# A change to a kernel

A Trainium2 kernel in raw Bass. Each change is traced through the code before it is run; then its result is given, and at the end why.

## The inputs

From the reference program:

~~~python
D_MODEL = 1024
BATCH = 1
SEQ = 256
DEPTH = 1
ATTN_HEAD_DIM = 64
ATTN_HEADS = D_MODEL // ATTN_HEAD_DIM
ATTN_KV_HEADS = ATTN_HEADS // 4
ATTN_GROUP = ATTN_HEADS // ATTN_KV_HEADS
WINDOW = 128
MLSTM_HEADS = 8
MLSTM_V_DIM = D_MODEL // MLSTM_HEADS
MLSTM_QK_DIM = MLSTM_V_DIM // 2
MLSTM_CHUNK = 64
CONV_WIDTH = 4
GATE_SOFTCAP = 15.0
D_FF = ((8 * D_MODEL // 3 + 127) // 128) * 128
FFN_RESIDUAL_WEIGHT = 0.5
NORM_EPS = 1e-6
SZ_AQ = ATTN_HEADS * ATTN_HEAD_DIM
SZ_AK = ATTN_KV_HEADS * ATTN_HEAD_DIM
SZ_AV = ATTN_KV_HEADS * ATTN_HEAD_DIM
SZ_MQ = MLSTM_HEADS * MLSTM_QK_DIM
SZ_MK = MLSTM_HEADS * MLSTM_QK_DIM
SZ_MV = MLSTM_HEADS * MLSTM_V_DIM
SZ_MO = MLSTM_HEADS * MLSTM_V_DIM
SZ_MI = MLSTM_HEADS
SZ_MF = MLSTM_HEADS
SZ_GATES = 2 * D_MODEL
F_OFFSET = SPLIT_POINTS[7]
IN_WIDTH = SPLIT_POINTS[8] + SZ_GATES
MEM_TOKENS = 256
EPS = 1e-6
GLA_HEADS = 4
GLA_DK = 64
GLA_DV = 128
GLA_GATE_RANK = 16
GLA_GATE_NORM = 16.0
GLA_CHUNK = 64
MLA_HEADS = 8
MLA_V = 64
def setup_inputs(seed=0):
    out = dict(first_inputs(seed))
    for name, value in second_inputs(seed + 1).items():
        if name != "x":
            out[name + "_2"] = value
    return out
def setup_inputs(seed=0):
    import zlib
    import numpy as np
    out = dict(_drawn_inputs(seed))
    spreads = {}
    factors = {'attn_sinks': 7.427,
     'mlstm_head_norm': 2.941,
     'norm_mix_2': 3.087,
     'gla_gate_b_2': 2.87,
     'gla_out_norm_2': 7.546,
     'mla_q_a_norm_2': 8.0,
     'mla_kv_a_norm_2': 8.0,
     'mla_q_norm_2': 8.0,
     'mla_k_norm_2': 8.0,
     'norm_xa_2': 8.0,
     'norm_mem_2': 8.0,
     'xa_q_norm_2': 8.0,
     'xa_k_norm_2': 8.0,
     'norm_ffn_2': 13.47,
     'ffn_conv_b_2': 18.749}
    for name, (base, spread) in spreads.items():
        noise = np.random.default_rng([zlib.crc32(name.encode()), seed]).standard_normal(out[name].shape)
        drawn = base * np.exp(spread * noise) if base else spread * noise
        out[name] = __import__('jax').numpy.asarray(drawn.astype(out[name].dtype))
    for name, factor in factors.items():
        out[name] = (out[name] * factor).astype(out[name].dtype)
    return out
~~~

## The kernel

This version passes the check below. Parts that the changes do not touch are left out, as marked.

~~~python
import numpy as np
import concourse.bass as bass
from concourse import mybir
from contextlib import ExitStack
P = 128
T = 256
TB = T // P
D = 1024
DC = D // P
FF = 2816
FC = FF // P
FP = FC // 2
SLAB = 11 * 256
VEC_LOADS, SMALL_LOADS = 27, 12
GW = 256 + 16
EPS = 1e-6
NEG = -1.0e30
C_ID, C_ONE = 0, 128
# ... lines 19 to 21 left out
C_FOLD = 1361
C_ALL = 1393
V_FFN1, V_MIX, V_FFN2, V_FINAL, V_MIX2, V_XA, V_MEM, V_FFN3 = 0, 8, 16, 24, 32, 40, 48, 56
V_BQ, V_BK, V_BMQK, V_BMO, V_BG = 64, 72, 74, 82, 90
# ... lines 26 to 97 left out
def build(nc, A, consts, out):
    f32, f32r, i32 = mybir.dt.float32, mybir.dt.float32r, mybir.dt.int32
    ALU, ACT = mybir.AluOpType, mybir.ActivationFunctionType
    MUL, ADD, SUB, MAX, MIN = ALU.mult, ALU.add, ALU.subtract, ALU.max, ALU.min
    SLAB0, ACC0, SLABS = first_numbers()
    ctx = ExitStack()
    with ctx:
# ... lines 105 to 107 left out
        def S(name):
            name = SHARED.get(name, (name, 0))[0]
            if name not in sems:
                sems[name] = ctx.enter_context(nc.semaphore("s_" + name))
            return sems[name]
        def signal(name, count):
            return S(name), SHARED.get(name, (name, 0))[1] + count
        raw = sb("raw", [P, 2, SLAB])
        half = sb("half", [P, 16])
        wh = sb("wh", [P, 2, SLAB], f32r)
        wl = sb("wl", [P, 2, SLAB], f32r)
        rest = sb("rest", [P, 16])
        xT = sb("xT", [P, DC, T])
        xn = sb("xn", [P, DC, T])
        sq = sb("sq", [P, 4, 512])
        cst = sb("cst", [P, C_ALL])
# ... lines 124 to 142 left out
        vv = sb("vv", [P, 4])
# ... lines 144 to 157 left out
        kr = sb("kr", [P, T])
        kpt = sb("kpt", [P, TB, 32])
        ktmp = sb("ktmp", [P, TB, 32])
# ... lines 161 to 163 left out
        e2 = sb("e2", [P, TB])
# ... lines 165 to 167 left out
        pe2 = sb("pe2", [P, TB])
        pen = sb("pen", [P, TB])
        eq = sb("eq", [P, TB])
        ev64 = sb("ev64", [P, TB])
        e6 = sb("e6", [P, TB])
# ... lines 173 to 268 left out
        L = [ctx.enter_context(nc.psum_tensor(f"acc{i}", [P, 512], f32)) for i in range(2)]
        Q = [ctx.enter_context(nc.psum_tensor(f"part{i}", [P, 512], f32)) for i in range(6)]
        ident = cst[:, C_ID:C_ID + P]
        ones = cst[:, C_ONE:C_ONE + P]
# ... lines 273 to 279 left out
        def f(ap):
            return ap.bitcast(f32)
# ... lines 282 to 287 left out
        w0 = xn
        mtok = sq[:, :, :].rearrange("p a t -> p (a t)").rearrange("p (b f) -> p b f", b=TB)
        rows = nc.dram_tensor("rows", (1, 8 * T), f32, kind="Internal").ap()
        AT_T = ((Q[2],), (Q[0], Q[1]))
        def at_bank(u, h):
            bank = Q[h % 2] if u % 2 else Q[2 + h % 2]
            return bank[:, h // 2 * 256:h // 2 * 256 + (u % 2 + 1) * P]
        def at_turned(u, b):
            return probT1[:, b, :] if u % 2 else sq[:, 3, :]
        M_HEADS = ((0, 1, 2), (3, 4, 5), (6, 7))
# ... lines 298 to 303 stand in the diff
        xkl, xql = al[:, 0:4, :], al[:, 4:8, :]
        xpl = ah[:, :, :].rearrange("p (b h) t -> p b h t", b=TB)
        qd, ki, ke = gq, two_t(cum[:, :]), two_t(zg[:, :])
# ... lines 307 to 314 left out
        def loaded(eng, s, i=0):
            eng.wait_ge(*signal(f"raw{s % 2}", 16 * (s // 2 + 1) + 16 * i))
        def lo_ready(eng, s, i, half):
            eng.wait_ge(*signal("w_lo", 2 * s + half + 1 + 4 * i))
        def slab_used(eng, s, i=0, half=1):
            eng.wait_ge(*signal("w_used", 2 * s + half + 1 + 4 * i))
# ... lines 321 to 357 left out
        def split_hi(act, s, i=0, only=None):
# ... lines 359 to 364 left out
            if s in EXTRA:
# ... lines 366 to 369 left out
                ins.then_inc(S("w_hi"), 2)
                return
            nk, nw = shape_of(s)
            for half, (a, b) in enumerate(halves(nk)):
# ... lines 374 to 379 left out
                nc.scalar.activation(wh[:, slot, a * nw:b * nw], raw[:, slot, a * nw:b * nw],
                                     ACT.Copy).then_inc(S("w_hi"), 1)
        def split_lo(dve, s, i=0, only=None):
            if s >= SLABS:
                return
            slot = s % 2
            if s in EXTRA:
                dve.wait_ge(*signal("w_hi", 2 * s + 2))
                for (d, r), (h, _) in zip(parts(EXTRA[s], wl, slot), parts(EXTRA[s], wh, slot)):
                    ins = nc.vector.tensor_tensor(d, r, f(h), SUB)
                ins.then_inc(S("w_lo"), 2)
                return
            nk, nw = shape_of(s)
            for half, (a, b) in enumerate(halves(nk)):
                if only is not None and half != only:
                    continue
                dve.wait_ge(*signal("w_hi", 2 * s + half + 1 + 4 * i))
                nc.vector.tensor_tensor(wl[:, slot, a * nw:b * nw], raw[:, slot, a * nw:b * nw],
                                        f(wh[:, slot, a * nw:b * nw]), SUB).then_inc(S("w_lo"), 1)
        block = ctx.enter_context(nc.Block())
        @block.sync
        def _(sp):
            sp.dma_start(cst[:, 0:P], consts[:, 0:P]).then_inc(S("ident"), 16)
            xrows = A["x"][0].rearrange("(b p) c -> p b c", p=P)
            gate1 = A["ffn1_w_gate"][0].rearrange("(k p) c -> p k c", p=P)
            for j in range(4):
                c = slice(j * 256, (j + 1) * 256)
                if j == 3:
                    sp.dma_start(raw[:, 0, 1536:2048].rearrange("p (k c) -> p k c", k=2), gate1[:, 6:8, 0:256]).then_inc(S("raw0"), 16)
# ... lines 409 to 411 left out
            def load(s, i, src, kind=None):
                if s >= 2:
                    sp.wait_ge(*signal("w_lo", 2 * s - 2 + 4 * i))
# ... lines 415 to 423 left out
                sp.dma_start(d, src).then_inc(S(f"raw{s % 2}"), 16)
# ... lines 425 to 471 left out
            def feed_forward(up, down, gate_w, up_w, down_w, between=None):
# ... lines 473 to 475 left out
                if s0 == 0:
                    for half in range(2):
                        sp.dma_start(raw[:, 1, half * 1024:(half + 1) * 1024].rearrange("p (k c) -> p k c", k=4),
                                     u[:, 4 * half:4 * half + 4, 0:256]).then_inc(S("raw1" if half else "raw_second"), 16)
                    load(2, 0, g[:, :, 256:512])
                    sp.dma_start(cst[:, P:C_ALL], consts[:, P:C_ALL]).then_inc(S("consts"), 16)
# ... lines 482 to 487 left out
                def up_slabs(i):
                    for r, w in ((0, g), (1, u)):
                        sp.wait_ge(*signal("w_lo", 2 * (s0 + r) - 2 + 4 * i))
                        d = raw[:, (s0 + r) % 2, 0:2048].rearrange("p (k c) -> p k c", k=8)
                        sp.dma_start(d, w[:, :, bass.ds(i * 256, 256)]).then_inc(S(f"raw{(s0 + r) % 2}"), 16)
# ... lines 493 to 510 left out
            sp.wait_ge(*signal("w_lo", 2 * VALUES - 2))
            wide = raw[:, VALUES % 2, 0:8 * GW].rearrange("p (k c) -> p k c", k=8)
            sp.dma_start(wide[:, :, 0:256], win[:, :, I_AV:I_AV + 256]).then_inc(S(f"raw{VALUES % 2}"), 16)
# ... lines 514 to 562 left out
        def _(pe):
# ... lines 564 to 602 left out
                return lambda k: k % 2 == 0 and pe.wait_ge(*signal(st + "_hi", k // 2 + 1))
            def norm_sums(st):
                pe.wait_ge(*signal(st + "_hs", 1))
# ... lines 606 to 619 stand in the diff
                    mm(Q[0][:, 0:T], ones, sq[:, 0, 0:T], start=True, stop=False)
                    mm(Q[0][:, 0:T], ones, sq[:, 0, T:512], start=False, stop=True).then_inc(S("n8_ss"), 1)
                    return
                pe.wait_ge(*signal(st + "_hs", 1))
                mm(Q[0][:, 0:T], ones, sq[:, 0, 0:T], start=True, stop=True).then_inc(S(st + "_ss"), 1)
            def norm_spread(st):
                pe.wait_ge(*signal(st + "_rc", 1))
                last = 4 if st == "n5" else 2
                for n in range(last):
                    ins = mm(Q[0][:, n * P:(n + 1) * P], rcol[:, n:n + 1].broadcast_to([P, P]), ident,
                             start=n == 0, stop=n == last - 1, skip_group_check=True)
# ... lines 631 to 636 left out
            def product(s, i, nk, n, xh, xl, k0=0, first=True, last=True, tokens=False,
                        before=None, stacked=False, part=None, used=(1, 1), nw=256, c0=0, narrow=None, high=None, own=False, low_last=False, ahead=None):
                o, slot = L[n % 2], s % 2
                for half, (ka, kb) in enumerate(halves(nk)):
                    if part is not None and half != part:
                        continue
                    if low_last:
                        pe.wait_ge(*signal("w_hi", 2 * s + half + 1 + 4 * i))
# ... lines 645 to 647 left out
                    for sweep, k in [(sweep, k) for sweep in sweeps for k in range(ka, kb)]:
# ... lines 649 to 662 left out
                        for m in range(2):
                            dst = o[:, m * T:(m + 1) * T]
# ... lines 665 to 680 left out
                    if used[half]:
                        ins.then_inc(S("w_used"), used[half])
# ... lines 683 to 709 left out
            def last_columns(s, n):
                banks = (L[n % 2], Q[5])
                for r in range(2):
                    slot = (s + r) % 2
                    for half, (ka, kb) in enumerate(halves(11)):
# ... lines 715 to 718 left out
                        for k, m in order:
                            c, t = slice(k * 256, (k + 1) * 256), slice(m * P, (m + 1) * P)
                            xa, xb = hh[:, 11 * r + k, t], hl[:, 11 * r + k, t]
                            for q, (a, b) in enumerate(((xa, wh[:, slot, c]), (xb, wh[:, slot, c]), (xa, wl[:, slot, c]))):
                                ins = mm(banks[m][:, 0:T], a, b, start=r + k + q == 0, stop=r == 1 and k == 10 and q == 2,
                                         skip_group_check=True)
# ... lines 725 to 785 left out
            pe.wait_ge(*signal("ident", 16))
            pe.wait_ge(*signal("g1_in", 16))
            nc.tensor.transpose(Q[4][:, 0:8], g1raw[0:8, :], cst[0:8, C_ID:C_ID + 8]).then_inc(S("g1_ps"), 1)
# ... lines 789 to 894 left out
            def m_transposes():
                pe.wait_ge(*signal("m_y", 3))
                for j in range(4):
                    for c in range(2):
                        for b in range(TB):
                            o, h = (c * TB + b) * P, 2 * j + c
                            ins = nc.tensor.transpose(Q[j][:, o:o + P], mtok[:, b, h * P:(h + 1) * P], ident)
# ... lines 902 to 906 left out
            attention_projection(3)
            by_pairs("pm", "mo", bh, bl)
            by_pairs("wo", "mg", ch, cl)
# ... lines 910 to 930 stand in the diff
                acc_freed(pe, ACC0["w2"])
                pe.wait_ge(*signal("n5_gs", 1))
                for c in range(2):
                    ins = mm(Q[0][:, c * T:(c + 1) * T], w2g[:, c * P:(c + 1) * P], kr[:, :],
                             start=c == 0, stop=True, skip_group_check=True)
# ... lines 936 to 945 stand in the diff
            open_acc(n + 1)
            product(s + 1, 0, 8, n + 1, ah, al, before=latent_hook)
            norm_spread("n5")
# ... lines 949 to 952 left out
            for j in range(4):
                t, w = slice((j % 2) * P, (j % 2 + 1) * P), slice((j // 2) * 512, (j // 2 + 1) * 512)
                mm(Q[2 + j][:, :], cqh[:, 2, t], wh[:, s % 2, w], start=True, stop=False)
                mm(Q[2 + j][:, :], cql[:, 2, t], wh[:, s % 2, w], start=False, stop=False)
                ins = mm(Q[2 + j][:, :], cqh[:, 2, t], wl[:, s % 2, w], start=False, stop=True)
# ... lines 958 to 964 left out
            for j in range(4):
# ... lines 966 to 968 left out
                t, dst = slice((j % 2) * P, (j % 2 + 1) * P), L[(n + j) % 2][:, 0:384]
# ... lines 970 to 1141 left out
            def xq_turned(r):
                acc_freed(pe, ACC0["xq"] + r)
                pe.wait_ge(*signal("e6", 1))
# ... lines 1145 to 1166 left out
            def xa_outputs(pair):
                def term(v, x, first=False, last=False):
                    for c in range(2):
                        h = 2 * pair + c
                        for b in range(TB):
                            ins = mm(Q[pair][:, c * T:(c + 1) * T], v[:, b, h * P:(h + 1) * P], x[:, b, h, :],
                                     start=first and c + b == 0, stop=last and c + b == 2, skip_group_check=True)
# ... lines 1174 to 1184 left out
                    pe.wait_ge(*signal("xa_pl", 4))
                    ins = term(xvh, xpl, last=True)
                ins.then_inc(S("xa_pv"), 1)
# ... lines 1188 to 1194 stand in the diff
            open_acc(n)
            product(s, 0, 8, n, mo, mlo, tokens=True, before=at((4, lambda: xq_turned(1)), (4, lambda: xa_scores(0)), (6, lambda: xa_scores(1))))
            open_acc(n + 1)
            product(s + 1, 0, 8, n + 1, mo, mlo, tokens=True, before=at((3, lambda: xa_transposes(0)), (4, lambda: xa_transposes(1)), (6, lambda: xa_outputs(0))))
            s, n = SLAB0["xo"], ACC0["xo"]
            for part in range(2):
                for k in range(2):
                    if part == 0:
                        open_acc(n + k)
                    product(s, 0, 4, n + k, mh, ml, before=normed_input("xo") if k == 0 else None,
                            high=high_input("xo") if k == 0 else None, part=part,
                            used=(0, 1), nw=512, c0=k * 256, own=(part, k) == (0, 1))
                    if (part, k) == (0, 0):
# ... lines 1208 to 1213 left out
        def _(act):
# ... lines 1215 to 1234 left out
            def norm_root(st):
                if st == "n5":
                    act.wait_ge(*signal("n5_v", 1))
                    A_(root[:, 0:4], vv[:, 0:4], ACT.Sqrt).then_inc(S(st + "_sd"), 1)
                elif st in WIDE:
                    act.wait_ge(*signal(st + "_ss", 1))
                    A_(std[:, 0:T], Q[0][:, 0:T], ACT.Sqrt, bias=eps).then_inc(S(st + "_sd"), 1)
                else:
                    act.wait_ge(*signal(st + "_ss", 1))
# ... lines 1244 to 1302 left out
            def attention(st, units, prob, sinks=False):
                def exps(u):
                    for h in range(4):
                        act.wait_ge(*signal(st + "_mx", 4 * u + h + 1))
                        w = units[u] * P
                        A_(prob[:, u % 2, h, 0:w], prob[:, u % 2, h, 0:w], ACT.Exp, bias=rmx[:, u % 2, h:h + 1],
                           scale=-1.0, accum_out=rsm[:, u % 2, h:h + 1]).then_inc(S(st + "_ex"), 1)
# ... lines 1310 to 1324 left out
            def first_split(ka, kb, sem):
                A_(wh[:, 0, ka * 256:kb * 256], raw[:, 0, ka * 256:kb * 256], ACT.Copy).then_inc(S(sem), 1)
# ... lines 1327 to 1351 left out
            A_(wh[:, 1, 0:1024], raw[:, 1, 0:1024], ACT.Copy).then_inc(S("w_hi"), 1)
            split_hi(act, 1, only=1)
            for b in range(TB):
                if b:
                    act.wait_ge(*signal("x_sq", b))
                A_(stmp[:, :, :].rearrange("p a t -> p (a t)"), xraw[:, b, :], ACT.Square, scale=1.0 / 32,
                   accum_out=vv[:, b:b + 1]).then_inc(S("x_sq"), 1)
# ... lines 1359 to 1361 left out
            A_(root[:, 0:2], vv[:, 0:2], ACT.Sqrt, bias=vv[:, 2:3]).then_inc(S("n1_sd"), 1)
# ... lines 1363 to 1382 left out
            def sigmoid(m):
                name, v, dst, k = ("wmo", V_BMO, sigo, m - 8) if m < 12 else ("wg", V_BG, gate, m - 12)
# ... lines 1385 to 1447 left out
            for j in range(4):
                act.wait_ge(*signal("mo_y", j + 1))
                A_(pairs(bh, j), pairs(xn, j), ACT.Copy).then_inc(S("mo_hi"), 1)
# ... lines 1451 to 1457 left out
            def memory_hi(q):
                if q == 0:
                    act.wait_ge(*signal("mem_in", 16))
                    for b in range(TB):
                        if b:
                            act.wait_ge(*signal("mem_sq", b))
                        A_(stmp[:, :, :].rearrange("p a t -> p (a t)"), memrow[:, b, :], ACT.Square, scale=1.0 / 32,
                           accum_out=ms7[:, b:b + 1]).then_inc(S("mem_sq"), 1)
# ... lines 1466 to 1471 left out
            feed_forward("f2u", "f2d", "n3", part=lambda j: norm_part("n5", V_MIX2, from_accs("f2d"), j), between=memory_hi)
            s, n = SLAB0["w2"], ACC0["w2"]
            split_hi(act, s + 1, only=1)
# ... lines 1475 to 1477 left out
            A_(sq[:, 2, 0:T], L[n % 2][:, 0:T], ACT.Square, scale=P ** -0.5).then_inc(S("la_sq"), 1)
            split_hi(act, s + 2)
            act.wait_ge(*signal("mem_sq", 2))
# ... lines 1481 to 1487 stand in the diff
            A_(rt2[:, :], e2[:, :], ACT.Sqrt).then_inc(S("kv_sd"), 1)
            split_hi(act, SLAB0["uq"])
# ... lines 1490 to 1493 left out
            A_(sq[:, 3, :], L[n % 2][:, :], ACT.Square, scale=1.0 / 16).then_inc(S("lq_sq"), 1)
# ... lines 1495 to 1497 left out
            def key_squares(j):
# ... lines 1499 to 1502 left out
                A_(sq[:, j // 2, j % 2 * 256:j % 2 * 256 + 256].rearrange("p (h e) -> p h e", h=4), by_head(Q[2 + j][:, :], 4)[:, :, 0:64],
                   ACT.Square).then_inc(S("k_sq"), 1)
            def query_squares(j):
# ... lines 1506 to 1509 left out
                A_(qsq[:, j, 0:384], L[(ACC0["uq"] + j) % 2][:, 0:384], ACT.Square).then_inc(S("q_sq"), 1)
# ... lines 1511 to 1514 left out
            def heads_in(i):
                b, g = i // 2 % 2, i // 4
                act.wait_ge(*signal("kq_T", (1, 3, 2, 4)[i] if i < 4 else i + 1))
                bank = (Q[0], Q[1], Q[4], Q[5], Q[2], Q[3], Q[4], Q[5])[i]
# ... lines 1519 to 1530 left out
            def ml_exps(u):
                w = (u % 2 + 1) * P
                for h in range(4):
                    act.wait_ge(*signal("ml_mx", 4 * u + h + 1))
                    A_(prob2[:, u % 2, h, 0:w], prob2[:, u % 2, h, 0:w], ACT.Exp, bias=rmx[:, u % 2, h:h + 1],
                       scale=-1.0, accum_out=rsm[:, u % 2, h:h + 1]).then_inc(S("ml_ex"), 1)
# ... lines 1537 to 1543 left out
            g0 = SLAB0["gg"]
# ... lines 1545 to 1604 left out
            for b in range(TB):
                act.wait_ge(*signal("gl_o", b + 1))
                A_(sq[:, b, :], (Q[5], Q[2])[b][:, :], ACT.Square).then_inc(S("gl_sq"), 1)
# ... lines 1608 to 1610 left out
            def xk_squares(r):
                acc_freed(act, ACC0["xk"] + r)
                A_(sq[:, 2 + r, :], xkt[:, r, :], ACT.Square).then_inc(S("xk_sq"), 1)
# ... lines 1614 to 1616 left out
            def xk_in(r, bank):
                act.wait_ge(*signal("xk_T", r + 1))
                A_(pairs(xkh, r), bank[:, :], ACT.Copy, scale=col(V_XK)).then_inc(S("xk_in"), 1)
# ... lines 1620 to 1651 left out
            def xq_squares(r):
# ... lines 1653 to 1658 left out
                A_(sq[:, 2 + r, :], L[n % 2][:, :], ACT.Square).then_inc(free_sem(n), 1)
            def xa_exps(u):
                for h in range(4):
                    act.wait_ge(*signal("xa_mx", 4 * u + h + 1))
                    A_(prob2[:, u, h, :], prob2[:, u, h, :], ACT.Exp, bias=rmx[:, u, h:h + 1],
                       scale=-1.0, accum_out=rsm[:, u, h:h + 1]).then_inc(S("xa_ex"), 1)
# ... lines 1665 to 1685 left out
            split_hi(act, s + 4, only=0)
# ... lines 1687 to 1689 left out
            split_hi(act, s + 4, only=1)
# ... lines 1691 to 1699 left out
                norm_part("n8", V_FFN3, from_accs("xo"), j)
            feed_forward("f3u", "f3d", "n8", conv=True)
        @block.vector
# ... lines 1703 to 1708 stand in the diff
                dve.wait_ge(*signal("dve_step", steps[0]))
            def norm_low(st, g, j, src=xT, xh=ah, xl=al):
                dve.wait_ge(*signal(st + "_hi", j + 1))
                for c in (2 * j, 2 * j + 1):
                    ins = V.scalar_tensor_tensor(xl[:, c, :], src[:, c, :], col(g + c), f(xh[:, c, :]), MUL, SUB)
# ... lines 1714 to 1717 left out
            def updating(name, evac, low):
                for k in range(4):
                    split_lo(dve, SLAB0[name] + k + 1)
                    evac(k // 2, k % 2)
                    if k >= 1:
                        low(k - 1)
                low(3)
# ... lines 1725 to 1752 left out
            def feed_forward(up, down, st, conv=False, low=None, between=None):
                s, n = SLAB0[up], ACC0[up]
                def body(i, last):
# ... lines 1756 to 1806 left out
                    V.tensor_tensor(rpair(hl, i), hid[:, :], f(rpair(hh, i)), SUB).then_inc(S(up + "_hl"), 1)
# ... lines 1808 to 1855 left out
            def attention(st, units, prob, scale, mask, yout, sink=None):
                def maxima(u):
# ... lines 1858 to 1861 left out
                    for h in range(4):
                        V.tensor_tensor_reduce(out=prob[:, u % 2, h, 0:w], in0=at_bank(u, h),
                                               in1=mask(units[u]), scale=-scale, scalar=sink(u, h) if sink else 3.0e38,
                                               op0=ADD, op1=MIN, accum_out=rmx[:, u % 2, h:h + 1]).then_inc(S(st + "_mx"), 1)
# ... lines 1866 to 1885 left out
            V.memset(vv[:, 2:3], EPS).then_inc(S("first_eps"), 1)
# ... lines 1887 to 1895 left out
            def first_rest(ka, kb, made, sem, count=1):
                c = slice(ka * 256, kb * 256)
                dve.wait_ge(*signal(made, count))
                V.tensor_tensor(wl[:, 0, c], raw[:, 0, c], f(wh[:, 0, c]), SUB).then_inc(S(sem), 1)
# ... lines 1900 to 1940 left out
            def scaled_out(name, k, dst):
                slab_used(dve, SLAB0[name] + k)
                V.tensor_tensor(dst, two_t(L[(ACC0[name] + k) % 2][:, :]), factor, MUL).then_inc(free_sem(ACC0[name] + k), 1)
# ... lines 1944 to 2000 left out
            def conv(c):
                part = std[:, (c % 2) * T:(c % 2 + 1) * T]
# ... lines 2003 to 2010 left out
            def m_gates():
# ... lines 2012 to 2019 left out
                V.tensor_tensor(gm, Gc[:, :], Mx[:, :], SUB).then_inc(S("m_gm"), 1)
# ... lines 2021 to 2030 left out
            def m_sums(g):
# ... lines 2032 to 2043 left out
                for b in range(TB):
                    ins = V.tensor_reduce(ssm[:, b, heads], by_head(mtok[:, b, h0 * P:(h0 + n) * P], n),
                                          axis=mybir.AxisListType.X, op=ADD)
# ... lines 2047 to 2124 left out
            for k in range(4):
# ... lines 2126 to 2132 left out
                V.tensor_tensor(pairs(cl, k), mgs[:, :], f(pairs(ch, k)), SUB).then_inc(S("mg_lo"), 1)
            updating("wo", add_to_x("wo", SLAB0["wo"], ACC0["wo"]), lambda j: norm_low("n3", V_FFN2, j))
            def memory_lo(q):
                if q == 0:
                    dve.wait_ge(*signal("mem_sq", 2))
                    V.tensor_scalar(e7[:, :], ms7[:, 0:2], EPS, EPS, ADD, MUL).then_inc(S("e7"), 1)
# ... lines 2139 to 2141 left out
                elif q < 3:
                    for j in (2 * q - 2, 2 * q - 1):
                        dve.wait_ge(*signal("mem_hi", j + 1))
                        for c in range(2):
                            k = 2 * j + c
                            ins = V.scalar_tensor_tensor(mlo[:, k, :], Q[2 + j][:, c * T:(c + 1) * T], col(V_MEM + k), f(mo[:, k, :]), MUL, SUB)
                        ins.then_inc(S("mem_lo"), 1)
            feed_forward("f2u", "f2d", "n3", low=lambda j: norm_low("n5", V_MIX2, j), between=memory_lo)
            s, n = SLAB0["w2"], ACC0["w2"]
            split_lo(dve, s + 1, only=1)
            slab_used(dve, s)
            dve.wait_ge(*signal("la_sq", 1))
# ... lines 2154 to 2162 stand in the diff
            V.tensor_scalar(ev64[:, :], vv[:, 0:2], 64 * EPS, None, MUL)
# ... lines 2164 to 2171 stand in the diff
            dve.wait_ge(*signal("rho2", 1))
            dve.wait_ge(*signal("sines", 1))
            V.reciprocal(a2[:, :], e2[:, :])
            V.tensor_tensor(pen[:, :], pe2[:, :], rho2[:, :], MUL)
            V.tensor_tensor(ktmp[:, :, 0:16], kpt[:, :, 16:32], sinT[:, :, 0:16], MUL)
            link(V.tensor_tensor(ktmp[:, :, 16:32], kpt[:, :, 0:16], sinT[:, :, 16:32], MUL))
            link(V.tensor_tensor(kpt[:, :, :], kpt[:, :, :], cosT[:, :, :], MUL))
            link(V.tensor_tensor(kpt[:, :, :], kpt[:, :, :], ktmp[:, :, :], ADD))
# ... lines 2180 to 2182 left out
            V.tensor_tensor(kr[:, :], L[n % 2][:, T:512], rstd[:, 0:T], MUL).then_inc(free_sem(n), 1)
# ... lines 2184 to 2186 left out
            for c in range(2):
                ins = V.scalar_tensor_tensor(cql[:, c, :], L[n % 2][:, c * T:(c + 1) * T], col(V_QA + c), f(cqh[:, c, :]), MUL, SUB)
# ... lines 2189 to 2193 left out
            def sums(dst, src, n):
                return V.tensor_reduce(dst, by_head(src, n), axis=mybir.AxisListType.X, op=ADD)
# ... lines 2196 to 2200 left out
            for j in range(4):
                dve.wait_ge(*signal("k_sq", j + 1))
                sums(ssk[:, j % 2, j // 2 * 4:j // 2 * 4 + 4], sq[:, j // 2, j % 2 * 256:j % 2 * 256 + 256], 4).then_inc(S("k_ss"), 1)
            query_in(0)
            dve.wait_ge(*signal("k_ss", 4))
            for b in range(TB):
# ... lines 2207 to 2218 stand in the diff
            link(V.reciprocal(rk[:, :, :], rk[:, :, :]))
            for b in range(TB):
# ... lines 2221 to 2224 left out
            link(ins)
# ... lines 2226 to 2236 left out
            def by_token(t, lo, hi):
                return t[:, :, lo:hi].rearrange("p b (a e) -> p b a e", a=1).broadcast_to([P, TB, 8, hi - lo])
            V.tensor_tensor(tr[:, :, :, 0:16], q8[:, :, :, 80:96], by_token(sinT, 0, 16), MUL)
# ... lines 2240 to 2245 stand in the diff
            for c in range(2):
                V.tensor_tensor_scan(cum[:, c * T:(c + 1) * T], cst[:, C_RESET:C_RESET + T], zg[:, c * T:(c + 1) * T],
                                     0.0, MUL, ADD).then_inc(S("gl_cum"), 1)
            dve.wait_ge(*signal("gl_cum", 2))
            c8 = cum[:, :].rearrange("p (n c) -> p n c", n=8)
            V.tensor_tensor(zg[:, :].rearrange("p (n c) -> p n c", n=8), c8, c8[:, :, 63:64].broadcast_to([P, 8, 64]), SUB)\
# ... lines 2252 to 2255 left out
            dve.wait_ge(*signal("eq", 1))
            for b in range(TB):
                ins = V.tensor_scalar(ssq[:, b, :], ssq[:, b, :], eq[:, b:b + 1], None, ADD)
            ins.then_inc(S("q_ms"), 1)
            split_lo(dve, g0 + 2)
# ... lines 2261 to 2263 left out
            def ml_maxima(u):
# ... lines 2265 to 2270 left out
                for h in range(4):
                    V.tensor_tensor_reduce(out=prob2[:, u % 2, h, 0:w], in0=Q[h % 2][:, (h // 2) * 256:(h // 2) * 256 + w],
                                           in1=mask, scale=nF[:, blk, 4 * g + h:4 * g + h + 1], scalar=3.0e38,
                                           op0=ADD, op1=MIN, accum_out=rmx[:, u % 2, h:h + 1]).then_inc(S("ml_mx"), 1)
# ... lines 2275 to 2292 left out
            def gl_state(k):
                dve.wait_ge(*signal("gl_dS", k + 1))
                bank = (Q[5], Q[2], Q[3])[k]
# ... lines 2296 to 2313 left out
            def gl_normed():
                for e in range(2):
                    dve.wait_ge(*signal("gl_sq", e + 1))
                    sums(gss[:, e, :], sq[:, e, :], 4).then_inc(S("gl_ss"), 1)
# ... lines 2318 to 2399 left out
            def low(j):
# ... lines 2401 to 2414 left out
            def xq_in(r):
                n = ACC0["xq"] + r
                dve.wait_ge(*signal("xq_hi", r + 1))
                V.scalar_tensor_tensor(pairs(xql, r), L[n % 2][:, :], col(V_XQ), f(pairs(xqh, r)), MUL, SUB).then_inc(S("xq_y"), 1)
            def xk_low(r):
                V.scalar_tensor_tensor(pairs(xkl, r), Q[2 + r][:, :], col(V_XK), f(pairs(xkh, r)), MUL, SUB).then_inc(S("xk_lo"), 1)
            def xa_low(u):
                for b in range(TB):
                    dve.wait_ge(*signal("xa_ph", 2 * u + b + 1))
                    c = slice(u * P, (u + 1) * P)
                    V.tensor_tensor(xpl[:, b, :, c], by_head(Q[2 + 2 * u + b][:, :], 4), f(xph[:, b, :, c]), SUB).then_inc(S("xa_pl"), 1)
            def xv_low(r):
                n = ACC0["xv"] + r
                dve.wait_ge(*signal("xv_hi", r + 1))
                for b in range(TB):
                    c = slice(r * 256, (r + 1) * 256)
                    ins = V.scalar_tensor_tensor(xvl[:, b, c], L[n % 2][:, b * 256:(b + 1) * 256], ms7[:, 2 + b:3 + b],
                                                 f(xvh[:, b, c]), MUL, SUB)
                ins.then_inc(free_sem(n), 1)
            def xa_maxima(u):
                dve.wait_ge(*signal("xa_sc", u + 1))
                for h in range(4):
                    V.tensor_tensor_reduce(out=prob2[:, u, h, :], in0=Q[2 + 2 * u + h // 2][:, (h % 2) * 256:(h % 2 + 1) * 256],
                                           in1=cst[:, C_ZERO:C_ZERO + 256], scale=nF3[:, u, h:h + 1], scalar=3.0e38,
                                           op0=ADD, op1=MIN, accum_out=rmx[:, u, h:h + 1]).then_inc(S("xa_mx"), 1)
            def xa_divided(u):
                dve.wait_ge(*signal("xa_ex", 4 * u + 4))
                link(V.reciprocal(rin[:, u, :], rsm[:, u, :]))
                for h in range(4):
                    ins = V.tensor_scalar(prob2[:, u, h, :], prob2[:, u, h, :], rin[:, u, h:h + 1], None, MUL)
                ins.then_inc(S("xa_pn"), 1)
# ... lines 2446 to 2452 stand in the diff
            xk_low(1)
            split_lo(dve, s + 2)
            xq_in(1)
            for r in range(2):
                dve.wait_ge(*signal("xq_ss", r + 1))
                ins = V.tensor_reduce(xms[:, :, 2 * r:2 * r + 2].rearrange("p b c -> p c b"),
                                      Q[r][:, :].rearrange("p (c b q) -> p c b q", c=2, b=TB), axis=mybir.AxisListType.X, op=ADD)
            link(ins)
            V.tensor_tensor(xms[:, :, :], xms[:, :, :], across(e6[:, :], 4), ADD).then_inc(S("xf_ms"), 1)
            split_lo(dve, s + 3, only=0)
            dve.wait_ge(*signal("xf_sd", 1))
            link(V.reciprocal(nF3[:, :, :], nF3[:, :, :]))
            link(V.tensor_scalar(nF3[:, :, :], nF3[:, :, :], -1.0, None, MUL))
            xa_maxima(0)
# ... lines 2467 to 2477 stand in the diff
                V.tensor_tensor(pairs(ml, j), Q[j][:, :], f(pairs(mh, j)), SUB).then_inc(S("xo_lo"), 1)
            def xo_added(k):
                n = ACC0["xo"] + k
                slab_used(dve, SLAB0["xo"] + k // 2, half=k % 2)
# ... lines 2482 to 2485 left out
            split_lo(dve, s + 1, only=0)
            xo_low(1)
            split_lo(dve, s + 1, only=1)
# ... lines 2489 to 2500 left out
        def _(pool):
            G = nc.gpsimd
            def norm_pairs(st):
                for j in range(1, 4):
# ... lines 2505 to 2509 left out
                    G.tensor_tensor(sq[:, 0, :], sq[:, 0, :], sq[:, j, :], ADD).then_inc(S(st + "_ps"), 1)
                    if st == "n5":
# ... lines 2512 to 2515 left out
                        G.tensor_tensor(pairs(xn, 0), pairs(xn, 0), pairs(xn, j), ADD).then_inc(S("n5_ps2"), 1)
                        if j == 3:
                            pool.wait_ge(*signal("n5_ps2", 3))
                            G.tensor_tensor(xn[:, 0, :], xn[:, 0, :], xn[:, 1, :], ADD).then_inc(S("n5_hs2"), 1)
            def norm_halves(st):
                pool.wait_ge(*signal(st + "_ps", 3))
                G.tensor_tensor(sq[:, 0, 0:T], sq[:, 0, 0:T], sq[:, 0, T:512], ADD).then_inc(S(st + "_hs"), 1)
            def feed_forward(up, first=0):
                with pool.Fori(first, FP) as i:
                    pool.wait_ge(*signal(up + "_si", i + 1))
                    G.tensor_tensor(two_t(sil[:, :]), two_t(sil[:, :]), factor, MUL).then_inc(S(up + "_sr"), 1)
            G.memset(gaterow[:, :, :, :], 0.0)
            G.memset(w2g[:, :], 0.0).then_inc(S("w2g0"), 1)
# ... lines 2529 to 2534 left out
            G.memset(pad[:, :, 0:3], 0.0).then_inc(S("pad0"), 1)
            def m_exponents(part):
# ... lines 2537 to 2546 left out
                for h in range(4 * part - 4, 4 * part):
                    a = cols[:, 0, 0, h:h + 1]
                    ins = G.tensor_scalar(w0[:, h, :], w0[:, h, :], a, a, MAX, SUB)
                ins.then_inc(S("m_D"), 1)
            for part in range(3):
                m_exponents(part)
            for g in range(2):
                pool.wait_ge(*signal("m_w", g + 1))
                for w in (w0, w1):
                    v = w[:, 4 * g:4 * g + 4, 0:P]
                    ins = G.affine_select(out=v, in_=v, pattern=[[0, 4], [1, P]], compare_op=ALU.is_ge, fill=0.0,
# ... lines 2558 to 2560 left out
            norm_halves("n3")
            feed_forward("f2u")
            norm_pairs("n5")
# ... lines 2564 to 2569 stand in the diff
                                across(bet[:, b, :], 32), MUL).then_inc(S("kt_pe"), 1)
# ... lines 2571 to 2580 stand in the diff
            feed_forward("f3u", 1)
def kernel(**inputs):
    import concourse.bacc as _bacc
# ... lines 2584 to 2597 left out
~~~

## The check

Each version is built for the chip and then run in the instruction-level simulator with its race detector on. The run must end, and the outputs must be finite and agree with the reference within bounds. A version can fail by a data race, a semaphore race, a deadlock, NaN or inf, wrong values, a read of memory that it has not written, or a refusal by the build. The simulator fills memory that was never written with NaN and refuses most reads of bytes that still belong to an earlier tile. The race detector takes semaphore waits and drains, with what follows from them, as order. Queue order serves between TensorE's matmuls and transposes, except in the row-tile case below; on another engine it does not order a compute instruction's write after an earlier compute instruction's read, whatever the distance. It also counts as data races, when nothing orders them, two engines on one PSUM bank and 32-partition quadrant, reads included; two matmuls from different row tiles of one tiling mode into one bank and quadrant; and two Pool instructions in which different Q7 cores both read or both write the same 16 partitions, the cores being counted from each operand's start partition. A wait on an engine's compute instruction covers its earlier compute instructions. Most reads of SBUF or PSUM bytes last written under another tensor's name are refused, padding included.

## Change 1, to the kernel above

~~~diff
--- before.py
+++ after.py
@@ -298,6 +298,7 @@
         M_BANKS = ((Q[2], Q[3]), (Q[4], Q[5]), (Q[0], Q[1]))
         ytok = xn[:, :, :].rearrange("p c t -> p (c t)").rearrange("p (b f) -> p b f", b=TB)
         xtok = ytok
+        KPE = 320
         yl = xn[:, :, :].rearrange("p c t -> p (c t)").rearrange("p (g f) -> p g f", g=2)[:, :, 512:1024]\
             .rearrange("p g (c t) -> p g c t", c=2)
         qsq = xn[:, :, :].rearrange("p (j c) t -> p j (c t)", c=2)
@@ -606,14 +607,11 @@
                 for b in range(TB):
                     ins = mm(Q[0][:, T + b:T + b + 1], sq[:, 0, b * P:(b + 1) * P], ones[:, 0:1],
                              start=b == 0, stop=True, skip_group_check=True)
-                if st != "n5":
-                    ins.then_inc(S(st + "_ss"), 1)
-            def gained_sums():
-                pe.wait_ge(*signal("n5_hs2", 1))
+                ins.then_inc(S(st + "_ss"), 1)
+            def squares_turned(bank, c, src):
                 for b in range(TB):
-                    ins = mm(Q[0][:, T + 2 + b:T + 3 + b], xn[:, 0, b * P:(b + 1) * P], ones[:, 0:1],
-                             start=False, stop=True, skip_group_check=True)
-                ins.then_inc(S("n5_ss"), 1)
+                    ins = nc.tensor.transpose(bank[:, c + b * P:c + (b + 1) * P], src[:, b * P:(b + 1) * P], ident)
+                return ins
             def norm_everywhere(st):
                 if st == "n8":
                     pe.wait_ge(*signal("n8_ps", 3))
@@ -910,21 +908,17 @@
             feed_forward("f2u", "f2d", "n3")
             def key_sums():
                 pe.wait_ge(*signal("la_sq", 1))
-                for b in range(TB):
-                    mm(Q[1][:, b:b + 1], sq[:, 2, b * P:(b + 1) * P], ones[:, 0:1], start=b == 0, stop=True,
-                       skip_group_check=True)
+                squares_turned(Q[1], 0, sq[:, 2, :])
                 pe.wait_ge(*signal("kpe", 1))
                 for b in range(TB):
-                    ins = mm(Q[1][:, 64 + 32 * b:96 + 32 * b], kr[:, b * P:(b + 1) * P], cst[:, C_FOLD:C_FOLD + 32],
-                             start=False, stop=True, skip_group_check=True)
+                    ins = mm(Q[1][:, KPE + 32 * b:KPE + 32 + 32 * b], kr[:, b * P:(b + 1) * P], cst[:, C_FOLD:C_FOLD + 32],
+                             start=b == 0, stop=True, skip_group_check=True)
                 ins.then_inc(S("kv_ps"), 1)
             def query_sums(c):
                 if c == 0:
                     pe.wait_ge(*signal("kv_rd", 1))
                     acc_freed(pe, ACC0["w2"] + 1)
-                for b in range(TB):
-                    ins = mm(Q[1][:, 2 + b:3 + b], sq[:, 3, c * T + b * P:c * T + (b + 1) * P], ones[:, 0:1],
-                             start=c + b == 0, stop=c == 1, skip_group_check=True)
+                ins = squares_turned(Q[1], c * T, sq[:, 3, c * T:(c + 1) * T])
                 if c == 1:
                     ins.then_inc(S("qs_ps"), 1)
             def gate_logits():
@@ -936,10 +930,12 @@
                 ins.then_inc(S("gl_z"), 1)
             def latent_hook(k):
                 if k == 3:
-                    norm_sums("n5")
+                    pe.wait_ge(*signal("n5_hs", 1))
+                    squares_turned(Q[0], 0, sq[:, 0, :])
                     key_sums()
                 elif k == 5:
-                    gained_sums()
+                    pe.wait_ge(*signal("n5_hs2", 1))
+                    squares_turned(Q[0], 256, xn[:, 0, :]).then_inc(S("n5_ss"), 1)
             s, n = SLAB0["w2"], ACC0["w2"]
             open_acc(n)
             product(s, 0, 8, n, ah, al, before=normed_input("n5"), high=high_input("n5"), stacked=True)
@@ -1188,7 +1184,8 @@
             s, n = SLAB0["xq"], ACC0["xq"]
             open_acc(n)
             product(s, 0, 8, n, mh, ml, before=normed_input("n6"))
-            norm_sums("n6")
+            pe.wait_ge(*signal("n6_hs", 1))
+            squares_turned(Q[0], T, sq[:, 0, :]).then_inc(S("n6_ss"), 1)
             open_acc(n + 1)
             product(s + 1, 0, 8, n + 1, mh, ml, before=at((7, lambda: xq_turned(0))))
             s, n = SLAB0["xv"], ACC0["xv"]
@@ -1481,7 +1478,7 @@
             A_(ms7[:, 2:4], ms7[:, 0:2], ACT.Sqrt, bias=eps).then_inc(S("mem_sd"), 1)
             act.wait_ge(*signal("kv_ps", 1))
             for b in range(TB):
-                ins = A_(ktmp[:, b, :], Q[1][:, 64 + 32 * b:96 + 32 * b], ACT.Square, accum_out=pe2[:, b:b + 1])
+                ins = A_(ktmp[:, b, :], Q[1][:, KPE + 32 * b:KPE + 32 + 32 * b], ACT.Square, accum_out=pe2[:, b:b + 1])
             ins.then_inc(S("kpe_sq"), 1)
             norm_root("n5")
             act.wait_ge(*signal("kv_e", 1))
@@ -1703,6 +1700,8 @@
         def _(dve):
             V = nc.vector
             steps = [0]
+            def over_row(dst, bank):
+                return V.tensor_reduce(dst, bank.rearrange("p (b q) -> p b q", b=TB), axis=mybir.AxisListType.X, op=ADD)
             def link(ins, n=1):
                 ins.then_inc(S("dve_step"), 1)
                 steps[0] += 1
@@ -2154,9 +2153,13 @@
             V.tensor_copy(kr[:, :], L[n % 2][:, T:512]).then_inc(S("kpe"), 1)
             V.scalar_tensor_tensor(cql[:, 2, :], L[n % 2][:, 0:T], col(V_KVA), f(cqh[:, 2, :]), MUL, SUB).then_inc(S("la_lo"), 1)
             split_lo(dve, s + 2)
+            dve.wait_ge(*signal("kv_ps", 1))
+            link(over_row(vv[:, 2:4], Q[0][:, 0:T]))
+            V.tensor_scalar(vv[:, 2:4], vv[:, 2:4], EPS, None, ADD)
+            link(over_row(e2[:, :], Q[1][:, 0:T]))
             dve.wait_ge(*signal("n5_ss", 1))
-            link(V.tensor_scalar(vv[:, 2:4], Q[0][:, T:T + 2], EPS, None, ADD))
-            V.scalar_tensor_tensor(vv[:, 0:2], vv[:, 2:4], EPS, Q[0][:, T + 2:T + 4], MUL, ADD).then_inc(S("n5_v"), 1)
+            link(over_row(vv[:, 0:2], Q[0][:, T:512]))
+            V.scalar_tensor_tensor(vv[:, 0:2], vv[:, 2:4], EPS, vv[:, 0:2], MUL, ADD).then_inc(S("n5_v"), 1)
             dve.wait_ge(*signal("n5_sd", 1))
             V.reciprocal(rcol[:, 0:4], root[:, 0:4]).then_inc(S("n5_rc"), 1)
             dve.wait_ge(*signal("n5_v", 1))
@@ -2164,8 +2167,8 @@
             dve.wait_ge(*signal("n5_rc", 1))
             V.tensor_tensor(rho2[:, :], rcol[:, 0:2], rcol[:, 0:2], MUL).then_inc(S("rho2"), 1)
             dve.wait_ge(*signal("kpe_sq", 1))
-            V.scalar_tensor_tensor(e2[:, :], vv[:, 0:2], EPS, Q[1][:, 0:2], MUL, ADD).then_inc(S("kv_e"), 1)
-            V.tensor_tensor(kpt[:, :, :], Q[1][:, 64:128].rearrange("p (b e) -> p b e", b=TB),
+            V.scalar_tensor_tensor(e2[:, :], vv[:, 0:2], EPS, e2[:, :], MUL, ADD).then_inc(S("kv_e"), 1)
+            V.tensor_tensor(kpt[:, :, :], Q[1][:, KPE:KPE + 64].rearrange("p (b e) -> p b e", b=TB),
                             gk32[:, :].rearrange("p (a e) -> p a e", a=1).broadcast_to([P, TB, 32]), MUL).then_inc(S("kv_rd"), 1)
             dve.wait_ge(*signal("kv_rd", 1))
             dve.wait_ge(*signal("kv_e", 1))
@@ -2207,12 +2210,11 @@
                 ins = V.tensor_scalar(ssk[:, b, :], ssk[:, b, :], a2[:, b:b + 1], pen[:, b:b + 1], MUL, ADD)
             ins.then_inc(S("k_ms"), 1)
             query_in(1)
-            split_lo(dve, SLAB0["gg"], only=0)
             query_in(2)
             g0, n0 = SLAB0["gg"], ACC0["gg"]
-            split_lo(dve, g0, only=1)
             dve.wait_ge(*signal("qs_ps", 1))
-            link(V.scalar_tensor_tensor(eq[:, :], vv[:, 0:2], EPS, Q[1][:, 2:4], MUL, ADD))
+            link(V.tensor_reduce(eq[:, :], Q[1][:, :].rearrange("p (c b q) -> p b c q", c=2, b=TB), axis=mybir.AxisListType.XY, op=ADD))
+            link(V.scalar_tensor_tensor(eq[:, :], vv[:, 0:2], EPS, eq[:, :], MUL, ADD))
             V.tensor_scalar(eq[:, :], eq[:, :], 96 * EPS, None, MUL).then_inc(S("eq"), 1)
             query_in(3)
             dve.wait_ge(*signal("k_sd", 1))
@@ -2240,6 +2242,7 @@
             link(V.tensor_tensor(tr[:, :, :, 16:32], q8[:, :, :, 64:80], by_token(sinT, 16, 32), MUL))
             link(V.tensor_tensor(q8[:, :, :, 64:96], q8[:, :, :, 64:96], by_token(cosT, 0, 32), MUL))
             V.tensor_tensor(q8[:, :, :, 64:96], q8[:, :, :, 64:96], tr, ADD).then_inc(S("qt"), 1)
+            dve.wait_ge(*signal("w_lo", 2 * g0 + 2))
             split_lo(dve, g0 + 1)
             dve.wait_ge(*signal("gl_l", 3))
             link(V.scalar_tensor_tensor(zg[:, :], zg[:, :], 0.0, lg[:, :], MIN, SUB))
@@ -2446,7 +2449,8 @@
             s = SLAB0["xq"]
             split_lo(dve, s + 1)
             dve.wait_ge(*signal("n6_ss", 1))
-            V.tensor_scalar(e6[:, :], Q[0][:, T:T + 2], EPS, P * EPS, ADD, MUL).then_inc(S("e6"), 1)
+            link(over_row(e6[:, :], Q[0][:, T:512]))
+            V.tensor_scalar(e6[:, :], e6[:, :], EPS, P * EPS, ADD, MUL).then_inc(S("e6"), 1)
             xq_in(0)
             dve.wait_ge(*signal("xk_in", 2))
             xk_low(0)
@@ -2467,11 +2471,10 @@
             xa_maxima(1)
             xa_divided(0)
             xa_divided(1)
-            dve.wait_ge(*signal("w_lo", 2 * (s + 3) + 2))
-            split_lo(dve, s + 4, only=0)
             xv_low(0)
             xa_low(0)
             xa_low(1)
+            dve.wait_ge(*signal("w_lo", 2 * (s + 4) + 1))
             split_lo(dve, s + 4, only=1)
             def xo_low(j):
                 dve.wait_ge(*signal("xo_hi", j + 1))
@@ -2564,6 +2567,14 @@
             pool.wait_ge(*signal("n5_ss", 1))
             G.memset(att[:, :, :], 0.0).then_inc(S("att0"), 1)
             pool.wait_ge(*signal("att0", 1))
+            def low_half(s, half, after):
+                part = slice(half * 1024, half * 1024 + 1024)
+                pool.wait_ge(*signal("w_hi", 2 * s + half + 1))
+                pool.wait_ge(*signal("w_lo", after))
+                G.tensor_tensor(wl[:, s % 2, part], raw[:, s % 2, part], f(wh[:, s % 2, part]), SUB).then_inc(S("w_lo"), 1)
+            s = SLAB0["gg"]
+            low_half(s, 0, 2 * s)
+            low_half(s, 1, 2 * s + 1)
             pool.wait_ge(*signal("k_bet", 1))
             for b in range(TB):
                 G.tensor_tensor(by_head(kt[:, b, :], 8)[:, :, 64:96], kpt[:, b:b + 1, :].broadcast_to([P, 8, 32]),
@@ -2571,10 +2582,8 @@
             norm_pairs("n6")
             norm_halves("n6")
             s = SLAB0["xq"] + 3
-            low = slice(1024, 2048)
-            pool.wait_ge(*signal("w_hi", 2 * s + 2))
-            pool.wait_ge(*signal("w_lo", 2 * s + 1))
-            G.tensor_tensor(wl[:, s % 2, low], raw[:, s % 2, low], f(wh[:, s % 2, low]), SUB).then_inc(S("w_lo"), 1)
+            low_half(s, 1, 2 * s + 1)
+            low_half(s + 1, 0, 2 * s + 2)
             pool.wait_ge(*signal("xa_pv", 2))
             G.memset(gpad[:, :, 0:2], 0.0).then_inc(S("gpad0"), 1)
             norm_pairs("n8")
~~~

### Trace

1. Hunks in order.
- H1: constant `KPE = 320`.
- H2: `norm_sums` always increments `_ss`; `gained_sums` is removed; `squares_turned` adds two fp32 transposes into a bank.
- H3: `key_sums` transposes `sq[:, 2]` into Q[1][:, 0:256], and the fold matmuls move to Q[1][:, 320:384] with `start=b == 0`; `query_sums` transposes `sq[:, 3]` into Q[1][:, c*256:(c+1)*256].
- H4: `latent_hook` transposes `sq[:, 0]` into Q[0][:, 0:256] at k=3, and `xn[:, 0]` into Q[0][:, 256:512] at k=5 with `n5_ss`.
- H5: the n6 sums become transposes into Q[0][:, 256:512], `n6_ss`.
- H6: the ScalarE Square reads Q[1][:, 320:384].
- H7: `over_row`, a VectorE reduce out of PSUM.
- H8: VectorE waits `kv_ps`, reduces Q[0][:, 0:256] into `vv[:, 2:4]` and Q[1][:, 0:256] into `e2`, waits `n5_ss`, reduces Q[0][:, 256:512] into `vv[:, 0:2]`.
- H9: `e2` is updated in place; `kpt` reads Q[1][:, 320:384].
- H10: two `split_lo` calls of slab g0 leave VectorE; `eq` comes from an XY reduce of Q[1].
- H11: VectorE waits `w_lo` >= 2*g0+2.
- H12: `e6` from `over_row` of Q[0][:, 256:512].
- H13: half 0 of slab xq+4 leaves VectorE; the `w_lo` wait changes.
- H14, H15: Pool `low_half` for g0 (both halves), xq+3 half 1, xq+4 half 0; `wl`, `raw`, `wh`, `w_hi`, `w_lo`.

2. Operands and values. Each transpose takes a [128, 128] fp32 SBUF slice and `ident` and writes 128 PSUM columns, 512 bytes, inside one 2 KiB bank; the highest column is 256+128+128 = 512. Each `over_row` has one PSUM input viewed [128, 2, 128] and a [128, 2] SBUF output. Transposing block b puts tokens on partitions and features on columns, so the row sum equals the old product with `ones[:, 0:1]`. For `eq`, column c*256 + b*128 + q is summed over c and q, which is the old accumulation over c. `squares_turned(Q[0], 0, sq[:, 0, :])` reads columns 0:256, written by Pool's `norm_halves` before `n5_hs`. The formulas are unchanged.

3. Written-bits in Q[1]. Trip b=0 writes columns 320:352 with start true; trip b=1 writes 352:384 with start false. The Trainium skill, PSUM — Partial Sum Buffer, states that a first matmul clears the bits of the bank, leaves the data, and that a later matmul overwrites where the bit is clear. Columns 0:256 keep the transposed squares and 352:384 is overwritten, as intended.

4. Who touches Q[0] after `kv_ps`? TensorE order inside `product(s + 1, ...)`:
- k=3: wait `n5_hs`, two transposes into Q[0][:, 0:256], then `key_sums`, whose last matmul raises `kv_ps` to 1.
- k=5: `pe.wait_ge(*signal("n5_hs2", 1))`, then two transposes into Q[0][:, 256:512], the second raising `n5_ss`.

VectorE: `dve.wait_ge(*signal("kv_ps", 1))`, then `over_row(vv[:, 2:4], Q[0][:, 0:T])`. The wait on `kv_ps` covers the k=3 transposes, so the bytes read are written. Is this read ordered against the k=5 transposes? It precedes `dve.wait_ge(*signal("n5_ss", 1))`, so it is not after them. For it to be before them TensorE must wait on something VectorE raises after the read. The hook waits only on `n5_hs2`, raised by Pool in `norm_pairs("n5")`, whose printed waits do not depend on this reduce. The product's own printed waits are `w_hi` and `w_lo` of slab s+1; VectorE's part, `split_lo(dve, s + 1, only=1)`, stands before the new read. Product lines 645 to 680 are left out. The read covers 128 partitions of bank Q[0], the write covers 128 partitions of the same bank at other columns. The same skill page states that a different address in the same bank and quadrant still collides. Nothing printed orders the two: a PSUM bank conflict between TensorE and VectorE.

5. Who touches Q[1] after `kv_ps`? ScalarE: `act.wait_ge(*signal("kv_ps", 1))`, then Square of Q[1][:, 320:352] and [352:384], raising `kpe_sq`. VectorE: `link(over_row(e2[:, :], Q[1][:, 0:T]))` after the same `kv_ps`. VectorE's `dve.wait_ge(*signal("kpe_sq", 1))` comes later, after `rho2`. In the old code every VectorE read of Q[1] here (`Q[1][:, 0:2]`, `Q[1][:, 64:128]`) stood behind that wait; the new reduce stands ahead of it. The reverse order would need ScalarE to wait on VectorE after the reduce. The lines just before its Square are printed: `split_hi(act, s + 2)`, a wait on `mem_sq`, the `ms7` Sqrt, the wait on `kv_ps`. None is such a wait; `n5_v` is waited for only in `norm_root("n5")`, after the Squares. The check counts two engines on one bank and quadrant as a race, reads included. Both read all four quadrants of Q[1]: a second bank conflict, shown by printed lines but for those left out of `split_hi`.

6. Same-engine neighbours in H8.
- `link(over_row(vv[:, 2:4], ...))` orders the in-place `tensor_scalar` after it.
- That `tensor_scalar` carries no increment, but the next `link` waits on a later VectorE instruction, which covers it before `vv[:, 2:4]` is read again.
- `link(over_row(vv[:, 0:2], ...))` precedes the in-place update; `e2` is linked long before H9 reads it.
- `eq` and `e6` each have a `link` between reduce and update.

These close on the links.

7. `query_sums` overwrites Q[1][:, 0:512], including 320:384. It waits `kv_rd`, raised by the `kpt` instruction, which follows the `e2` reduce on VectorE and the wait on `kpe_sq`. Both readers are covered by `pe.wait_ge(*signal("kv_rd", 1))`.

8. `w_lo` counts at g0. Each slab adds 2, so slab g0-1 ends at 2*g0. Pool waits 2*g0, raises to 2*g0+1, waits that, raises to 2*g0+2. VectorE's next increment, `split_lo(dve, g0 + 1)`, stands behind `w_lo` >= 2*g0+2. Pool needs `att0` and `w_hi` only, and runs this before `k_bet`. The removed calls took their two `w_hi` waits from VectorE; Pool repeats them. The halves 0:1024 and 1024:2048 assume an 8 by 256 slab; `shape_of` is left out. The chain has one incrementer at each count.

9. `w_lo` at xq, with x = SLAB0["xq"]. VectorE's `split_lo(dve, s + 3, only=0)` gives 2x+7. Pool, with s = x+3, waits 2s+1 = 2x+7 and gives 2x+8, then waits `w_hi` 2x+9 and `w_lo` 2s+2 = 2x+8 and gives 2x+9. VectorE waits 2*(x+4)+1 = 2x+9 and gives 2x+10. Slab x+4 is the 4 by 512 `xo` slab, half 0 being 1024 columns. The counts agree. Both Pool instructions start at partition 0, so the cores match.

10. H5 writes Q[0][:, 256:512], the bank `norm_sums("n6")` wrote at the same point under the same `n6_hs` wait; `xq_turned` waits `e6`, raised after the linked reduce. That wait closes the reuse.

11. Weighing. Values, operands and semaphore counts hold in steps 2, 3 and 6 to 10. Steps 4 and 5 leave two bank accesses unordered, and the detector judges order by waits, so they stand on every schedule. Step 5 (ScalarE against VectorE on Q[1]) rests on printed lines but for those left out of `split_hi`; step 4 (TensorE against VectorE on Q[0]) arises at the same point of the run. Both come before any of the moved `w_lo` work. The forecast is a data race of the PSUM bank kind.

Verdict before the run: it fails with a data race (chance of passing: 3 in 100).

### Result

The version failed with a data race.

~~~text
PsumBankConflict: PSUM bank conflict (core 0): PE WRITE(part0) and the earlier DVE READ(part0) both use PSUM bank 2, partitions 0-31, and nothing orders them: the earlier instruction is DVE instruction #656 and engine PE is only synchronized with DVE instructions through #652.
Prior Instruction I-9166 : DVE TensorReduce wait:S[s_mixer2_pe]>=1 out=[dt.float32@vv_set+2:[[4, 128], [1, 2]]] in=[dt.float32@part0_set:[[512, 128], [128, 2], [1, 128]]] op=AluOpType.add axis=AxisListType.X  update:S[s_dve_step]++1
Current Instruction I-4662 :  PE Matmult wait:S[s_n5_hs2]>=1 out=[dt.float32@part0_set+256:[[512, 128], [1, 128]]] in=[dt.float32@cst_set:[[1393, 128], [1, 128]], dt.float32@xn_set:[[2048, 128], [1, 128]]] start_tensor_calc=True stop_tensor_calc=True is_transpose=True tile_size=(128, 128) tile_position=(0, 0) 
~~~

## Trying a fix

Step 4 found it: I-4662, the `n5_hs2` transpose into `part0_set+256`, is unordered against I-9166, DVE #656, which reads `part0_set` into `vv_set+2`; PE knows DVE only through #652. The first reduce belongs behind `n5_ss`. Step 5's `e2` reduce belongs behind `kpe_sq`.

~~~diff
--- before.py
+++ after.py
@@ -2154,9 +2154,7 @@
             V.scalar_tensor_tensor(cql[:, 2, :], L[n % 2][:, 0:T], col(V_KVA), f(cqh[:, 2, :]), MUL, SUB).then_inc(S("la_lo"), 1)
             split_lo(dve, s + 2)
-            dve.wait_ge(*signal("kv_ps", 1))
+            dve.wait_ge(*signal("n5_ss", 1))
             link(over_row(vv[:, 2:4], Q[0][:, 0:T]))
             V.tensor_scalar(vv[:, 2:4], vv[:, 2:4], EPS, None, ADD)
-            link(over_row(e2[:, :], Q[1][:, 0:T]))
-            dve.wait_ge(*signal("n5_ss", 1))
             link(over_row(vv[:, 0:2], Q[0][:, T:512]))
             V.scalar_tensor_tensor(vv[:, 0:2], vv[:, 2:4], EPS, vv[:, 0:2], MUL, ADD).then_inc(S("n5_v"), 1)
@@ -2168,4 +2166,5 @@
             V.tensor_tensor(rho2[:, :], rcol[:, 0:2], rcol[:, 0:2], MUL).then_inc(S("rho2"), 1)
             dve.wait_ge(*signal("kpe_sq", 1))
+            link(over_row(e2[:, :], Q[1][:, 0:T]))
             V.scalar_tensor_tensor(e2[:, :], vv[:, 0:2], EPS, e2[:, :], MUL, ADD).then_inc(S("kv_e"), 1)
             V.tensor_tensor(kpt[:, :, :], Q[1][:, KPE:KPE + 64].rearrange("p (b e) -> p b e", b=TB),
~~~

`n5_ss` covers all four transposes into Q[0], and `norm_spread` writes that bank only after `n5_rc`, behind both reduces. `kpe_sq` covers the ScalarE Squares, and `kv_rd` still holds back `query_sums`. The links keep `vv` and `e2` ordered, the step count is unchanged, and no wait becomes circular. The remaining risk is a second fault hidden later, in the Pool halves, the XY reduce or left-out users of the banks. Chance of passing: 77 in 100.

The patched version passed the check.

The run confirms that the patched version passes the check; it was not run on a chip. The patch cures both bank conflicts by order and keeps the transposes and the reduces. It gives up the early start: the `vv[:, 2:4]` reduce may no longer run before the `k == 5` transposes, nor the `e2` reduce beside the Squares. No run tested the `e2` move alone, and no further place to mend shows in the printed lines.

## Why change 1 failed

Two engines that access one PSUM bank in the same quadrant need an order, even at different columns or when both only read. The rule comes from the check and from the Trainium skill, PSUM — Partial Sum Buffer. Before the change, VectorE read `Q[0]` here only behind `n5_ss` and `Q[1]` only behind `kpe_sq`.

A chip would be harmed when the accesses overlap: the page reports a collision error with status 1004 and mostly wrong data for the reader.

The trace in hindsight. Step 4 decided it. It misstates what is printed, though: the only wait printed in `product` is on `w_hi`, under `if low_last`; no `w_lo` wait is printed there, and lines 648, 663 and 664 of the range that it calls left out are printed. It rested on left-out lines of `product`, a doubt that the message settles. Step 11 did not say which conflict comes first; the run met the one on `Q[0]`. The conflict of step 5 on `Q[1]` was not reported by the first run, and the patched version does not have it, so no run shows it by itself. Step 8 assumed the slab shape from the left-out `shape_of`. Its sentence that Pool needs `att0` and `w_hi` only is false: the printed lines also make Pool wait for `n5_ss` and for `w_lo`. Step 2 credited `n5_hs` to `norm_halves`, but no printed line calls `norm_halves("n5")`; that too is an assumption.

To carry over. When a PSUM read is moved ahead to an earlier semaphore, list every other engine's access to that bank in a 32-partition quadrant that the read touches, at any columns, between the new wait and the old one, and find a wait that orders each against the read.
